# A change to a kernel

A Trainium2 kernel in raw Bass. Each change is traced through the code before it is run; then its result is given, and at the end why.

## The inputs

From the reference program:

~~~python
D_MODEL = 1024
BATCH = 1
SEQ = 256
DEPTH = 2
EPS = 1e-6
MIX_W = 512
N_BRANCH = 4
A_HEADS = 4
A_V_DIM = MIX_W // A_HEADS
A_QK_DIM = A_V_DIM // 2
ATTN_Q_BLOCK = 128
B_HEADS = 4
B_HEAD_DIM = MIX_W // B_HEADS
MOBA_BLOCK = 256
MOBA_TOPK = 3
MOBA_Q_CHUNK = 16
C_WIDTH = MIX_W
C_GROUPS = 8
C_GROUP_DIM = C_WIDTH // C_GROUPS
C_CONV = 4
LRU_C = 8.0
D_HEADS = 4
D_HEAD_DIM = MIX_W // D_HEADS
D_CONV = 4
DELTA_CHUNK = 64
IN_SIZES = (MIX_W, MIX_W, MIX_W,
            MIX_W, MIX_W, MIX_W,
            C_WIDTH, C_WIDTH,
            MIX_W, MIX_W, MIX_W, MIX_W,
            D_HEADS, D_HEADS)
IN_COLS = sum(IN_SIZES)
FFN_DENSE = 2816
N_EXPERTS = 8
TOP_K = 2
FFN_EXPERT = 3584
N_DENSE = (DEPTH + 1) // 2
N_MOE = DEPTH // 2
kernel_name = "hybrid_gated_parallel_mixers_moe"
~~~

The reference program's inputs, by name, type and shape:

~~~text
x: float32 [1, 256, 1024]
norm_mix: float32 [2, 1024]
norm_ffn: float32 [2, 1024]
norm_final: float32 [1024]
w_in: float32 [2, 1024, 6152]
lam_q1: float32 [2, 64]
lam_k1: float32 [2, 64]
lam_q2: float32 [2, 64]
lam_k2: float32 [2, 64]
a_subln: float32 [2, 128]
c_conv_w: float32 [2, 4, 512]
c_conv_b: float32 [2, 512]
c_w_a: float32 [2, 8, 64, 64]
c_b_a: float32 [2, 8, 64]
c_w_x: float32 [2, 8, 64, 64]
c_b_x: float32 [2, 8, 64]
c_lambda: float32 [2, 512]
d_conv_w: float32 [2, 4, 1536]
d_A_log: float32 [2, 4]
d_dt_bias: float32 [2, 4]
d_norm: float32 [2, 128]
w_gate: float32 [2, 1024, 4, 1024]
b_gate: float32 [2, 4, 1024]
w_branch: float32 [2, 4, 512, 1024]
w_out: float32 [2, 1024, 1024]
ffn_w1: float32 [1, 1024, 2816]
ffn_w3: float32 [1, 1024, 2816]
ffn_w2: float32 [1, 2816, 1024]
router: float32 [1, 1024, 8]
moe_w1: float32 [1, 8, 1024, 3584]
moe_w3: float32 [1, 8, 1024, 3584]
moe_w2: float32 [1, 8, 3584, 1024]
~~~

## The kernel

This version passes the check below. Parts that the changes do not touch are left out, as marked.

~~~python
import math
from contextlib import ExitStack
import concourse.bass as bass
from concourse import mybir
F32 = mybir.dt.float32
F32R = mybir.dt.float32r
I32 = mybir.dt.int32
ALU = mybir.AluOpType
ACT = mybir.ActivationFunctionType
AX = mybir.AxisListType.X
P = 128
LAYERS, SEQ, DM = 2, 256, 1024
TT = SEQ // P
KD = DM // P
MIX = 512
# ... lines 16 to 19 left out
UC = 256
UNIT = KD * UC
MIX_SLOTS, FFN_SLOTS = 2, 6
NEG = -1.0e30
LRU_C = 8.0
EXPERTS, TOP_K = 8, 2
FFN, FFE = 2816, 3584
CHUNK = UC
DENSE_CHUNKS, MOE_CHUNKS = FFN // CHUNK, FFE // CHUNK
OVERFLOWS = (TOP_K * SEQ) // (P + 1)
PASSES = EXPERTS + OVERFLOWS
# ... lines 31 to 36 left out
C_IDENT, C_ONES, C_TRI, C_TRIX, C_CAUSAL, C_NEGT = 0, 128, 256, 384, 512, 768
# ... lines 38 to 41 left out
C_COLS = C_HALF + 32
# ... lines 43 to 52 left out
class Order:
    def __init__(self, eng, own):
        self.eng, self.own, self.count, self.open = eng, own, {}, []
    def run(self, ins, sem=None):
        sem = self.own if sem is None else sem
        ins.then_inc(sem, 1)
        self.count[sem.name] = self.count.get(sem.name, 0) + 1
        if sem not in self.open:
            self.open.append(sem)
    def settle(self):
        for sem in self.open:
            self.eng.wait_ge(sem, self.count[sem.name])
        self.open = []
    def step(self, ins, sem=None):
        self.run(ins, sem)
        self.settle()
def mixer_schedule():
# ... lines 70 to 93 left out
    out += chain + attn + [("stage", 0)]
    for j in range(BRANCHES * 4):
        out.append(("branch", j))
        if j % 4 == 0 and j < 12:
# ... lines 98 to 107 stand in the diff
    return last
def hybrid_trunk(nc, x, consts, params, cdiag, mix_units, dense_units, moe_units, norm_final, out):
    with ExitStack() as ctx:
        def sb(name, shape, dt=F32):
            return ctx.enter_context(nc.sbuf_tensor(name, shape, dt))
# ... lines 113 to 117 left out
        con = sb("con", [P, C_COLS])
        par = sb("par", [P, P_COLS])
        h = sb("h", [P, TT, DM])
        raw = [sb(f"raw{i}", [P, UNIT])[:, :] for i in range(MIX_SLOTS)]
        w_hi = [sb(f"w_hi{i}", [P, UNIT])[:, :].bitcast(F32R) for i in range(2)]
# ... lines 123 to 128 stand in the diff
        work_c = sb("work_c", [P, 6, NB, SEQ])
        work_d = sb("work_d", [P, 12 * (SEQ + 3)])
        work_e = sb("work_e", [P, 3, NB * SEQ])
        dcv = sb("dcv", [P, 12, SEQ])
        zt = sb("zt", [P, TT, MIX])
        dexp = sb("dexp", [P, TT, HEADS, P])
        sm = sb("sm", [P, 2, 2, SEQ])
        wT = sb("wT", [P, 2, SEQ])
        def in_gates(b0, b1):
            return gates[:, b0:b1, :].rearrange("p k t -> p (k t)")
        xs = in_gates(0, 8).rearrange("p (a d) -> p a d", a=TT)
# ... lines 140 to 142 left out
        cpad = in_gates(24, 29)[:, 0:NB * (SEQ + 3)].rearrange("p (b t) -> p b t", b=NB)
        dtmp, dusel = (in_gates(b, b + 4).rearrange("p (t h d) -> p t h d", t=TT, h=HEADS) for b in (24, 28))
        ot = zt[:, :, :].rearrange("p t (h d) -> p t h d", h=HEADS)
        banks_all = ctx.enter_context(nc.psum_tensor("banks_all", [P, 8, 512], F32))
        psum = [banks_all[:, i, :] for i in range(8)]
        ident = con[:, C_IDENT:C_IDENT + P]
        ones = con[:, C_ONES:C_ONES + P]
        tri = con[:, C_TRI:C_TRI + P]
        trix = con[:, C_TRIX:C_TRIX + P]
# ... lines 152 to 162 left out
        def heads_of(view):
            return view.rearrange("p (t h d) -> p t h d", t=TT, h=HEADS)
# ... lines 165 to 174 left out
        oT = [view.rearrange("p (b t) -> p b t", b=NB) if view is not None else oT_c[:, :, :]
              for view in (work_e[:, 0, :], work_e[:, 1, :], None, work_e[:, 2, :])]
        staged = [(x_hi[:, 0:NB, :], x_lo[:, 0:NB, :]),
                  tuple(v.rearrange("p (b t) -> p b t", b=NB) for v in (st_hi, st_lo))]
        ffn_raw = raw + [work_c[:, 2 * i:2 * i + 2, :, :].rearrange("p a b t -> p (a b t)") for i in range(3)]
        ffn_raw += [dcv[:, 0:8, :].rearrange("p b t -> p (b t)")]
# ... lines 181 to 186 stand in the diff
        xsel = in_gates(16, 20).rearrange("p (k s) -> p k s", k=KD)
        yexp = in_gates(20, 24)
        at = [0]
        def cols(n):
# ... lines 191 to 203 left out
        def cols2(n):
            at2[0] += n
            return work_d[:, at2[0] - n:at2[0]]
        lg, eq, one1, one2, pick, gsel, member, vslot = (cols2(16) for _ in range(8))
# ... lines 208 to 216 stand in the diff
            sp_arg sp_exp c_conv_ready c_gates_psum c_tanh c_a_t c_coef c_sqrt c_gelu_arg c_gelu_tanh
            ba_psum ba_cols ba_act dg_ready
            d_conv_ready d_tanh_ready d_silu_ready d_tok_psum d_tok_ready d_ss_ready d_rs_ready
            d_unit_ready d_back_psum d_T_ready d_cum_psum d_gcum_ready d_args_ready d_exp_ready d_ub_ready
            d_kk_psum d_u_ready d_xy_init dusel_ready inv_p_psum inv_p_ready inv_x_psum xy_ready
            r0_ready v0_psum v0_ready s_psum s_ready ks_psum ks_taken r1_ready v1_psum v1_ready
            o_psum o_ss_ready o_rs_ready z_tanh d_out_ready d_oT_psum
            at_s_psum at_s_taken at_max_ready at_exp_ready at_w_ready at_t_psum at_t_ready at_o_psum
# ... lines 225 to 230 stand in the diff
        for name in names.split():
            S[name] = sem(name)
        slot_loaded = [sem(f"slot_loaded{i}") for i in range(FFN_SLOTS)]
        def clear_semaphores():
            nums = sorted(s.num for s in sem_list)
            assert nums == list(range(nums[0], nums[-1] + 1))
            with nc.Block() as block:
                @block.sync
                def _(sp):
                    sp.sem_clear(range(nums[0], nums[-1] + 1))
        with nc.Block() as block:
            @block.sync
            def _(sp):
                sp.dma_start(con[:, :], consts).then_inc(S["in_loaded"], 16)
                sp.dma_start(h[:, :, :], x.rearrange("(t p) d -> p t d", p=P)).then_inc(S["in_loaded"], 16)
                sp.wait_ge(S["in_loaded"], 32)
        clear_semaphores()
        def norm_act(act, o):
            for t in range(TT):
                o.run(act.activation(in_gates(8, 12), h[:, t, :], ACT.Square,
                                     scale=DM ** -0.5, accum_out=ss[:, t:t + 1]), S["sumsq_ready"])
                o.settle()
        def pool_rsqrt(pool, o, n, scale, eps, ready):
# ... lines 254 to 279 left out
        def norm_split_act(act, o):
            for t in range(TT):
                for q in range(2):
                    act.wait_ge(S["xraw_ready"], 2 * t + q + 1)
                    cut = (slice(None), slice(4 * q, 4 * q + 4), slice(t * P, (t + 1) * P))
                    o.run(act.activation(x_hi[cut], xraw[cut], ACT.Copy), S["x_hi_ready"])
        def norm_split_dve(dve, o):
            for t in range(TT):
                for q in range(2):
                    dve.wait_ge(S["x_hi_ready"], 2 * t + q + 1)
                    dve.wait_ge(S["xraw_ready"], 2 * t + q + 1)
                    cut = (slice(None), slice(4 * q, 4 * q + 4), slice(t * P, (t + 1) * P))
                    o.run(dve.tensor_tensor(x_lo[cut], xraw[cut], x_hi[cut].bitcast(F32), ALU.subtract),
                          S["x_lo_ready"])
        def softplus_dve(dve, o, n, sem_arg, sem_exp, count):
# ... lines 295 to 297 left out
            dve.wait_ge(sem_exp, count)
# ... lines 299 to 313 left out
        def mixer_block(layer):
            with nc.Block() as block:
                @block.sync
                def _(sp):
# ... lines 318 to 321 left out
                    for u in range(MIX_UNITS):
                        if u >= MIX_SLOTS:
                            sp.wait_ge(S["unit_lo"], 2 * (u - MIX_SLOTS) + 2)
                        sp.dma_start(raw[u % MIX_SLOTS],
                                     mix_units[bass.ds(layer, 1), u, :, :].rearrange("l p c -> p (l c)")
                                     ).then_inc(slot_loaded[u % MIX_SLOTS], 16)
                @block.tensor
                def _(pe):
                    def unit(u, k):
                        return [w[u % 2].rearrange("p (k c) -> p k c", k=k) for w in (w_hi, w_lo)]
                    def proj(j):
# ... lines 333 to 339 left out
                        if U_Z <= u < U_A or u in (16, 17, 22, 23):
                            def operands(a, b, k):
                                return x[b][:, k, f * P:(f + 1) * P], w[a][:, k, :]
                        else:
                            def operands(a, b, k):
# ... lines 345 to 563 left out
                def _(act):
# ... lines 565 to 567 left out
                    def split_hi(half):
                        u, f = divmod(half, 2)
                        if u < MIX_UNITS:
                            if u >= 2:
                                act.wait_ge(S["unit_done"], u - 1)
                            act.wait_ge(slot_loaded[u % MIX_SLOTS], 16 * (u // MIX_SLOTS + 1))
                            cut = (slice(None), slice(f * UNIT // 2, (f + 1) * UNIT // 2))
                            copy(w_hi[u % 2][cut], raw[u % MIX_SLOTS][cut], S["unit_hi"])
# ... lines 576 to 587 left out
                    def proj(j):
# ... lines 589 to 614 left out
                        else:
                            for f in range(2):
                                b = 2 * (u - U_GATE) + f
                                ins = act.activation(gates[:, b, :], bank[:, f, :], ACT.Tanh,
# ... lines 619 to 653 left out
                    def d_tok(part):
                        if part == 0:
                            d_tanh(2)
                        for n in ((0, 1, 2, 3), (4, 5))[part]:
# ... lines 658 to 660 left out
                            copy((qtok, ktok, vtok)[g][:, t], hb(psum[3 + n % 5]), S["d_tok_ready"],
                                 scale=0.5 if g == 2 else 1.0)
# ... lines 663 to 774 left out
                def _(dve):
                    o = Order(dve, S["dve_own"])
                    TMPD = dtmp
                    def split_lo(half):
                        u, f = divmod(half, 2)
                        if u < MIX_UNITS:
                            dve.wait_ge(S["unit_hi"], half + 1)
                            cut = (slice(None), slice(f * UNIT // 2, (f + 1) * UNIT // 2))
                            o.run(dve.tensor_tensor(w_lo[u % 2][cut], raw[u % MIX_SLOTS][cut],
                                                    w_hi[u % 2][cut].bitcast(F32),
                                                    ALU.subtract), S["unit_lo"])
# ... lines 786 to 813 left out
                    def conv(dst, src, w, n0, n1, bias, ready):
                        for tap in range(TAPS):
                            for b in range(n0, n1):
                                col = w[:, b * TAPS + tap:b * TAPS + tap + 1]
                                if tap == 0 and bias is None:
                                    ins = dve.tensor_scalar(dst[:, b, :], src[:, b, 0:SEQ], col, None, ALU.mult)
                                elif tap == 0:
                                    ins = dve.tensor_scalar(dst[:, b, :], src[:, b, 0:SEQ], col, bias[:, b:b + 1],
                                                            ALU.mult, ALU.add)
                                else:
                                    ins = dve.scalar_tensor_tensor(dst[:, b, :], src[:, b, tap:tap + SEQ], col,
# ... lines 825 to 976 left out
                    def at_s(i):
# ... lines 978 to 988 left out
                        scale = (64 if b == 0 else P) ** -0.5
# ... lines 990 to 1013 left out
                    def at_oT(b):
# ... lines 1015 to 1026 left out
                        else:
                            o.settle()
                            dve.sem_inc(S["a_out_ready"], 1)
# ... lines 1030 to 1082 left out
        AHEAD = 2
        def over_chunks(eng, n, step):
            with eng.Fori(0, n // 2) as j:
                step(2 * j, 0, j)
                step(2 * j + 1, 1, j)
            if n % 2:
                step(n - 1, 0, n // 2)
        def load_chunk(sp, source, base, base_half):
            def step(c, half, j):
                sp.wait_ge(S["h13_psum"], base + c + 1)
                for i in range(2):
                    sp.dma_start(ffn_raw[3 * half + i], source(3 * c + i)).then_inc(slot_loaded[3 * half + i], 16)
                sp.wait_ge(S["w2_used"], base + c + 1)
                sp.dma_start(ffn_raw[3 * half + 2], source(3 * c + 2)).then_inc(slot_loaded[3 * half + 2], 16)
            return step
        def pe_chunks(pe, n, base, base_half, xT, width, product):
            def up(c, half, j):
                pe.wait_ge(S["f_hT_ready"], base + c + 1)
                for i in range(2):
                    pe.wait_ge(slot_loaded[3 * half + i], (base_half + j + 1) * 16)
                    w = ffn_raw[3 * half + i].rearrange("p (k c) -> p k c", k=KD)
                    for f in range(2):
                        for k in range(KD):
                            last = pe.matmul(psum[2 * half + i][:, f * width:(f + 1) * width],
                                             w[:, k, f * P:(f + 1) * P], xT[:, k, :], start=(k == 0),
                                             stop=(k == KD - 1))
                last.then_inc(S["h13_psum"], 1)
            def down(c, half, j, first=False, final=False):
                pe.wait_ge(S["f_hT_ready"], base + c + AHEAD + 1)
                pe.wait_ge(slot_loaded[3 * half + 2], (base_half + j + 1) * 16)
                w = ffn_raw[3 * half + 2].rearrange("p (f c) -> p f c", f=2)
                for f in range(2):
                    last = product(hT[half][:, f * width:(f + 1) * width], w[:, f, :], first and f == 0,
                                   final and f == 1)
                last.then_inc(S["w2_used"], 1)
            up(0, 0, 0)
            up(1, 1, 0)
            down(0, 0, 0, first=True)
            with pe.Fori(0, (n - 2) // 2) as j:
                up(2 * j + 2, 0, j + 1)
                down(2 * j + 1, 1, j)
                up(2 * j + 3, 1, j + 1)
                down(2 * j + 2, 0, j + 1)
            if n % 2:
                up(n - 1, 0, n // 2)
                down(n - 2, 1, n // 2 - 1)
                down(n - 1, 0, n // 2, final=True)
            else:
                down(n - 1, 1, n // 2 - 1, final=True)
        def act_chunk(act, base, width):
            def step(c, half, j):
                act.wait_ge(S["h13_psum"], base + c + AHEAD + 1)
                act.wait_ge(S["f_hT_ready"], base + c + 1)
                act.activation(fth[half][:, 0:2 * width], psum[2 * half][:, 0:2 * width], ACT.Tanh,
                               scale=0.5).then_inc(S["f_tanh"], 1)
            return step
        def dve_chunk(dve, base, width):
            def step(c, half, j):
                n = 2 * width
                dve.wait_ge(S["f_tanh"], base + c + 1)
                dve.scalar_tensor_tensor(fs[half][:, 0:n], fth[half][:, 0:n], 1.0, psum[2 * half][:, 0:n],
                                         ALU.add, ALU.mult).then_inc(S["f_h_ready"], 1)
                dve.wait_ge(S["w2_used"], base + c + 1)
                dve.wait_ge(S["f_h_ready"], base + c + 1)
                dve.tensor_tensor(hT[half][:, 0:n], fs[half][:, 0:n], psum[2 * half + 1][:, 0:n],
                                  ALU.mult).then_inc(S["f_hT_ready"], 1)
            return step
        def dense_block():
            with nc.Block() as block:
                @block.sync
                def _(sp):
                    over_chunks(sp, DENSE_CHUNKS, load_chunk(
                        sp, lambda u: dense_units[bass.ds(u, 1), :, :].rearrange("l p c -> p (l c)"), 0, 0))
                    sp.wait_ge(S["w2_used"], DENSE_CHUNKS + AHEAD)
                @block.tensor
                def _(pe):
                    pe.sem_inc(S["h13_psum"], AHEAD)
                    pe.sem_inc(S["w2_used"], AHEAD)
                    norm_pe(pe)
                    pe.wait_ge(S["xraw_ready"], 4)
                    def product(lhsT, w, first, final):
                        for t in range(TT):
                            for n in range(2):
                                last = pe.matmul(psum[4 + 2 * t + n][:, :], lhsT[:, t * P:(t + 1) * P],
                                                 w[:, n * 512:(n + 1) * 512], start=first, stop=final)
                        return last
                    pe_chunks(pe, DENSE_CHUNKS, 0, 0, xraw, SEQ, product)
                @block.scalar
                def _(act):
                    norm_act(act, Order(act, S["act_own"]))
                    over_chunks(act, DENSE_CHUNKS, act_chunk(act, 0, SEQ))
# ... lines 1174 to 1177 left out
                def _(dve):
                    o = Order(dve, S["dve_own"])
                    dve.sem_inc(S["f_hT_ready"], AHEAD)
                    norm_dve(dve, o, par_of("norm_ffn"))
                    over_chunks(dve, DENSE_CHUNKS, dve_chunk(dve, 0, SEQ))
                    dve.wait_ge(S["w2_used"], DENSE_CHUNKS + AHEAD)
                    for t in range(TT):
                        for n in range(2):
                            v = h[:, t, n * 512:(n + 1) * 512]
# ... lines 1187 to 1210 stand in the diff
                    for t in range(TT):
                        for k in range(KD):
                            last = pe.matmul(psum[0][:, 8 * t:8 * t + 8], xraw[:, k, t * P:(t + 1) * P], r[:, k, :],
                                             start=(k == 0), stop=(k == KD - 1))
                    last.then_inc(S["rt_psum"], 1)
                    pe.wait_ge(S["rt_member"], 1)
                    m = member.rearrange("p (t e) -> p t e", t=TT)
                    pe.matmul(psum[1][:, 0:8], trix, m[:, 0, :], start=True, stop=True)
                    pe.matmul(psum[1][:, 8:16], ones, m[:, 0, :], start=True, stop=False)
                    pe.matmul(psum[1][:, 8:16], trix, m[:, 1, :], start=False, stop=True)
# ... lines 1221 to 1284 stand in the diff
                    erev = con[:, C_EREV:C_EREV + EXPERTS]
                    def te(c):
                        return c.rearrange("p (t e) -> p t e", t=TT)
                    def each_t(row):
                        return row.unsqueeze(1).to_broadcast([P, TT, EXPERTS])
                    def each_e(c):
                        return c.unsqueeze(2).to_broadcast([P, TT, EXPERTS])
                    def best(src, value, chosen):
                        o.step(dve.tensor_reduce(value, te(src), AX, ALU.max))
                        o.step(dve.tensor_tensor(te(eq), te(src), each_e(value), ALU.is_equal))
                        o.step(dve.tensor_tensor(te(eq), te(eq), each_t(erev), ALU.mult))
                        o.step(dve.tensor_reduce(fi, te(eq), AX, ALU.max))
                        o.step(dve.tensor_tensor(te(chosen), each_t(erev), each_e(fi), ALU.is_equal))
# ... lines 1298 to 1303 left out
                    o.step(dve.tensor_tensor(dm, m1, m0, ALU.subtract), S["rt_arg"])
# ... lines 1305 to 1314 left out
                    o.step(dve.tensor_scalar(over, psum[1][:, 16:24], float(P), None, ALU.is_gt))
                    o.step(dve.memset(onesE, 1.0))
                    o.step(dve.tensor_tensor_scan(incl, onesE, over, 0.0, ALU.mult, ALU.add))
                    o.step(dve.tensor_tensor(pos, incl, over, ALU.subtract))
                    so = slot_of.rearrange("p (t q) -> p t q", t=TT)
                    go = gate_of.rearrange("p (t q) -> p t q", t=TT)
# ... lines 1321 to 1327 stand in the diff
                        o.step(dve.scalar_tensor_tensor(sq, pos, float(q), over, ALU.is_equal, ALU.mult))
                        o.step(dve.tensor_tensor(tmp8, sq, eidx, ALU.mult))
                        o.step(dve.tensor_reduce(table[:, EXPERTS + q:EXPERTS + q + 1], tmp8, AX, ALU.add))
                        for src, dst, shift in ((vslot, so, -float(P)), (gsel, go, 0.0)):
                            o.step(dve.tensor_tensor(te(pick), te(src), each_t(sq), ALU.mult))
                            o.step(dve.tensor_reduce(fi, te(pick), AX, ALU.add))
# ... lines 1334 to 1366 stand in the diff
            with nc.If(layer < 1):
                dense_block()
            with nc.Else():
                moe_block()
            clear_semaphores()
        with nc.Block() as block:
            gain_row = raw[0][:, 0:DM]
            @block.sync
            def _(sp):
                sp.dma_start(gain_row, norm_final).then_inc(S["in_loaded"], 16)
                for t in range(TT):
                    sp.wait_ge(S["xs_ready"], t + 1)
                    sp.dma_start(out[t * P:(t + 1) * P, :], xs[:, t, :]).then_inc(S["out_stored"], 16)
                sp.wait_ge(S["out_stored"], TT * 16)
# ... lines 1381 to 1477 left out
~~~

## The check

Each version is built for the chip and then run in the instruction-level simulator with its race detector on. The run must end, and the outputs must be finite and agree with the reference within bounds. A version can fail by a data race, a semaphore race, a deadlock, NaN or inf, wrong values, a read of memory that it has not written, or a refusal by the build. The simulator fills memory that was never written with NaN and refuses most reads of bytes that still belong to an earlier tile.

## Change 1, to the kernel above

~~~diff
--- before.py
+++ after.py
@@ -98,10 +98,10 @@
             out.append(("stage", j // 4 + 1))
     out += [("out", j) for j in range(DM // UC)]
     return out
-def product3(pe, out, operands, n, hi_ready=None, lo_ready=None, count=0):
+def product3(pe, out, operands, n, hi_ready=None, lo_ready=None, count=None):
     for i, (a, b) in enumerate(((0, 0), (0, 1), (1, 0))):
         for k in range(n):
-            if k % (n // 2) == 0 and b == 0 and count:
+            if k % (n // 2) == 0 and b == 0 and count is not None:
                 pe.wait_ge(lo_ready if a else hi_ready, count + k // (n // 2))
             lhsT, rhs = operands(a, b, k)
             last = pe.matmul(out, lhsT, rhs, start=(i == 0 and k == 0), stop=(i == 2 and k == n - 1))
@@ -123,6 +123,8 @@
         w_lo = [sb(f"w_lo{i}", [P, UNIT])[:, :].bitcast(F32R) for i in range(2)]
         x_hi, x_lo = (sb(n, [P, KD, SEQ])[:, :, :].bitcast(F32R) for n in ("x_hi", "x_lo"))
         st_hi, st_lo = (sb(n, [P, 4 * SEQ])[:, :].bitcast(F32R) for n in ("st_hi", "st_lo"))
+        ht_hi, ht_lo = ([v[:, i * CHUNK:(i + 1) * CHUNK].bitcast(F32R) for i in range(2)]
+                        for v in (sb("ht_hi", [P, 2 * CHUNK]), sb("ht_lo", [P, 2 * CHUNK])))
         small = sb("small", [P, 512])
         gates = sb("gates", [P, BRANCHES * KD, SEQ])
         oT_c = sb("oT_c", [P, NB, SEQ])
@@ -181,6 +183,10 @@
         hT = [dexp[:, :, :, :].rearrange("p t h d -> p (t h d)")[:, i * 512:(i + 1) * 512] for i in range(2)]
         fth = [in_gates(28, 32)[:, i * 512:(i + 1) * 512] for i in range(2)]
         fs = [in_gates(24, 28)[:, i * 512:(i + 1) * 512] for i in range(2)]
+        hf = [zt[:, i, 0:CHUNK] for i in range(2)]
+        w_parts = [(w_hi[0], w_lo[0]), (w_hi[1], w_lo[1]),
+                   tuple(v.rearrange("p k t -> p (k t)") for v in (x_hi, x_lo))]
+        xsel_hi, xsel_lo = (v.rearrange("p (k s) -> p k s", k=KD) for v in (st_hi, st_lo))
         sel = sm[:, 0, :, 0:P]
         selg = sm[:, 1, :, 0:P]
         selgT = wT[:, 0, :]
@@ -208,9 +214,9 @@
         m0, m1, dm, em, p0, p1, fi = (cols2(2) for _ in range(7))
         cnt, over, pos, incl, tmp8, onesE = (cols2(EXPERTS) for _ in range(6))
         selq = cols2(OVERFLOWS * EXPERTS)
-        slot_of, gate_of = cols2(TT * PASSES), cols2(TT * PASSES)
-        table = cols2(PASSES + 1)
-        table_i = sb("table_i", [P, PASSES + 1], I32)
+        slot_of, gate_of = cols2(TT * (PASSES + 1)), cols2(TT * (PASSES + 1))
+        table = cols2(PASSES + 2)
+        table_i = sb("table_i", [P, PASSES + 2], I32)
         names = """in_loaded small_loaded act_own dve_own pool_own
             sumsq_ready rstd_ready xs_ready xT_psum xraw_ready x_hi_ready x_lo_ready
             unit_hi unit_lo unit_done proj_evac st_hi_ready st_lo_ready acc_hi_ready acc_lo_ready
@@ -225,6 +231,8 @@
             at_o_taken a_ss_ready a_rs_ready a_out_ready at_oT_psum lam_arg lam_exp
             c_out_ready oA_ready oB_ready oD_ready br_psum br_taken acc_ready out_psum
             h13_psum f_tanh f_h_ready f_hT_ready y_psum w13_used w2_used f_out_taken
+            h1_psum h3_psum hT_psum f_s_ready f_hi_ready f_lo_ready
+            w1_hi w1_lo w3_hi w3_lo w2_hi w2_lo xsel_ready xsel_hi_ready xsel_lo_ready
             rt_psum rt_arg rt_exp rt_member rank_psum table_ready
             sel_ready gather_psum gather_ready selT_psum selT_ready y_ready scat_psum scat_taken out_stored"""
         S = {}
@@ -1187,24 +1195,41 @@
                             o.run(dve.scalar_tensor_tensor(v, psum[4 + 2 * t + n][:, :], 0.5, v, ALU.mult, ALU.add))
                     o.settle()
         def moe_block():
-            n_passes = PASSES
+            n = MOE_CHUNKS
+            kinds = ("w1", "w3", "w2")
+            def half_of(view, f):
+                return view[:, f * UNIT // 2:(f + 1) * UNIT // 2]
             with nc.Block() as block:
                 @block.sync
                 def _(sp):
+                    def load(row, i, slot):
+                        sp.dma_start(ffn_raw[2 * i + slot], moe_units[row, :, :].rearrange("l p c -> p (l c)")
+                                     ).then_inc(slot_loaded[2 * i + slot], 16)
+                    def load_chunk_of(expert, c, q, slot):
+                        for i, kind in enumerate(kinds):
+                            sp.wait_ge(S[kind + "_lo"], 2 * q - 2)
+                            load(bass.ds((expert * n + c) * 3 + i, 1), i, slot)
+                    for c in range(2):
+                        for i in range(3):
+                            load(slice(3 * c + i, 3 * c + i + 1), i, c)
                     sp.wait_ge(S["table_ready"], 1)
-                    total = sp.value_load(table_i[0:1, PASSES:PASSES + 1], min_val=EXPERTS, max_val=PASSES)
-                    with sp.Fori(0, n_passes) as p:
+                    total = sp.value_load(table_i[0:1, PASSES + 1:PASSES + 2], min_val=EXPERTS, max_val=PASSES)
+                    with sp.Fori(0, PASSES) as p:
                         expert = sp.value_load(table_i[0:1, bass.ds(p, 1)], min_val=0, max_val=EXPERTS - 1)
+                        after = sp.value_load(table_i[0:1, bass.ds(p + 1, 1)], min_val=0, max_val=EXPERTS - 1)
                         with sp.If(p < total):
-                            over_chunks(sp, MOE_CHUNKS, load_chunk(
-                                sp, lambda u: moe_units[bass.ds(expert * (3 * MOE_CHUNKS) + u, 1), :, :]
-                                .rearrange("l p c -> p (l c)"), p * MOE_CHUNKS, p * (MOE_CHUNKS // 2)))
+                            with sp.Fori(0, (n - 2) // 2) as j:
+                                for k in range(2):
+                                    load_chunk_of(expert, 2 * j + 2 + k, p * n + 2 * j + 2 + k, k)
+                            for k in range(2):
+                                load_chunk_of(after, k, p * n + n + k, k)
                         with sp.Else():
                             sp.nop()
+                    for slot in slot_loaded:
+                        sp.wait_ge(slot, total * (n // 2 * 16) + 16)
                 @block.tensor
                 def _(pe):
-                    pe.sem_inc(S["h13_psum"], AHEAD)
-                    pe.sem_inc(S["w2_used"], AHEAD)
+                    pe.sem_inc(S["w2_used"], 1)
                     norm_pe(pe)
                     pe.wait_ge(S["xraw_ready"], 4)
                     r = par_of("router").rearrange("p (k e) -> p k e", k=KD)
@@ -1221,64 +1246,159 @@
                     pe.matmul(psum[1][:, 16:24], ones, m[:, 0, :], start=True, stop=False)
                     pe.matmul(psum[1][:, 16:24], ones, m[:, 1, :], start=False, stop=True).then_inc(S["rank_psum"], 1)
                     pe.wait_ge(S["table_ready"], 1)
-                    total = pe.value_load(table_i[0:1, PASSES:PASSES + 1], min_val=EXPERTS, max_val=PASSES)
-                    with pe.Fori(0, n_passes) as p:
+                    total = pe.value_load(table_i[0:1, PASSES + 1:PASSES + 2], min_val=EXPERTS, max_val=PASSES)
+                    def gather(p):
+                        for k in range(KD):
+                            for t in range(TT):
+                                last = pe.matmul(psum[6 + k // 4][:, (k % 4) * P:(k % 4 + 1) * P],
+                                                 xs[:, t, k * P:(k + 1) * P], sel[:, t, :], start=(t == 0),
+                                                 stop=(t == TT - 1))
+                        last.then_inc(S["gather_psum"], 1)
+                    def scatter(t, p):
+                        pe.wait_ge(S["y_ready"], p * 2 + 2)
+                        pe.wait_ge(S["selT_ready"], p + 1)
+                        pe.wait_ge(S["scat_taken"], p * 4 + 2 * t + 2)
+                        for m in range(2):
+                            last = pe.matmul(psum[6 + m][:, :], selgT[:, t * P:(t + 1) * P],
+                                             yexp[:, m * 512:(m + 1) * 512], start=True, stop=True)
+                        last.then_inc(S["scat_psum"], 1)
+                    def up(i, par_, q):
+                        w = [v.rearrange("p (k c) -> p k c", k=KD) for v in w_parts[i]]
+                        x = (xsel_hi, xsel_lo)
+                        product3(pe, psum[par_][:, i * CHUNK:(i + 1) * CHUNK],
+                                 lambda a, b, k: (x[b][:, k, :], w[a][:, k, :]), KD,
+                                 S[kinds[i] + "_hi"], S[kinds[i] + "_lo"], q * 2 + 1
+                                 ).then_inc(S[("h1_psum", "h3_psum")[i]], 1)
+                    def turn(par_, q):
+                        pe.wait_ge(S["f_h_ready"], q + 1)
+                        for f in range(2):
+                            last = pe.transpose(psum[2 + par_][:, f * P:(f + 1) * P], hf[par_][:, f * P:(f + 1) * P],
+                                                ident)
+                        last.then_inc(S["hT_psum"], 1)
+                    def down(par_, q, first=False, final=False):
+                        w = [v.rearrange("p (f c) -> p f c", f=2) for v in w_parts[2]]
+                        x = (ht_hi[par_], ht_lo[par_])
+                        pe.wait_ge(S["f_lo_ready"], q + 1)
+                        for i, (a, b) in enumerate(((0, 0), (0, 1), (1, 0))):
+                            for f in range(2):
+                                if b == 0:
+                                    pe.wait_ge(S["w2_lo" if a else "w2_hi"], q * 2 + f + 1)
+                                for m in range(2):
+                                    last = pe.matmul(psum[4 + m][:, :], x[b][:, f * P:(f + 1) * P],
+                                                     w[a][:, f, m * 512:(m + 1) * 512],
+                                                     start=first and i == 0 and f == 0, stop=final and i == 2 and f == 1)
+                        last.then_inc(S["w2_used"], 1)
+                    def step(par_, q):
+                        up(0, par_, q)
+                        turn(1 - par_, q - 1)
+                        up(1, par_, q)
+                        down(1 - par_, q - 1)
+                    pe.wait_ge(S["sel_ready"], 1)
+                    gather(0)
+                    with pe.Fori(0, PASSES) as p:
                         with pe.If(p < total):
-                            pe.wait_ge(S["sel_ready"], p + 1)
-                            pe.wait_ge(S["scat_taken"], p * 4 + 4)
-                            for k in range(KD):
-                                for t in range(TT):
-                                    last = pe.matmul(psum[6 + k // 4][:, (k % 4) * P:(k % 4 + 1) * P],
-                                                     xs[:, t, k * P:(k + 1) * P], sel[:, t, :], start=(t == 0),
-                                                     stop=(t == TT - 1))
-                            last.then_inc(S["gather_psum"], 1)
+                            q0 = p * n
+                            pe.wait_ge(S["xsel_lo_ready"], p * 2 + 2)
+                            up(0, 0, q0)
+                            scatter(0, p)
+                            up(1, 0, q0)
+                            scatter(1, p)
+                            up(0, 1, q0 + 1)
+                            turn(0, q0)
+                            pe.wait_ge(S["scat_taken"], p * 4 + 6)
                             for t in range(TT):
-                                last = pe.transpose(psum[4][:, t * P:(t + 1) * P], selg[:, t, :], ident)
+                                last = pe.transpose(psum[6][:, t * P:(t + 1) * P], selg[:, t, :], ident)
                             last.then_inc(S["selT_psum"], 1)
-                            pe.wait_ge(S["gather_ready"], p * 2 + 2)
-                            pe.wait_ge(S["selT_ready"], p + 1)
-                            def product(lhsT, w, first, final):
-                                for n in range(2):
-                                    last = pe.matmul(psum[4 + n][:, :], lhsT, w[:, n * 512:(n + 1) * 512],
-                                                     start=first, stop=final)
-                                return last
-                            pe_chunks(pe, MOE_CHUNKS, p * MOE_CHUNKS, p * (MOE_CHUNKS // 2), xsel, P, product)
-                            pe.wait_ge(S["y_ready"], p * 2 + 2)
-                            for t in range(TT):
-                                if t == 1:
-                                    pe.wait_ge(S["scat_taken"], p * 4 + 6)
-                                for n in range(2):
-                                    last = pe.matmul(psum[6 + n][:, :], selgT[:, t * P:(t + 1) * P],
-                                                     yexp[:, n * 512:(n + 1) * 512], start=True, stop=True)
-                                last.then_inc(S["scat_psum"], 1)
+                            up(1, 1, q0 + 1)
+                            down(0, q0, first=True)
+                            with pe.Fori(0, (n - 2) // 2) as j:
+                                for k in range(2):
+                                    step(k, q0 + 2 * j + 2 + k)
+                            pe.wait_ge(S["sel_ready"], p + 2)
+                            pe.wait_ge(S["selT_ready"], p + 2)
+                            gather(p + 1)
+                            turn(1, q0 + n - 1)
+                            down(1, q0 + n - 1, final=True)
                         with pe.Else():
                             pe.nop()
+                    for t in range(TT):
+                        scatter(t, total)
                 @block.scalar
                 def _(act):
                     norm_act(act, Order(act, S["act_own"]))
+                    def split_hi(i, q, slot, loads):
+                        act.wait_ge(slot_loaded[2 * i + slot], loads * 16)
+                        for f in range(2):
+                            act.activation(half_of(w_parts[i][0], f), half_of(ffn_raw[2 * i + slot], f),
+                                           ACT.Copy).then_inc(S[kinds[i] + "_hi"], 1)
+                    for i in range(2):
+                        split_hi(i, 0, 0, 1)
+                    for m in range(2):
+                        act.activation(yexp[:, m * 512:(m + 1) * 512], con[:, 0:512], ACT.Copy,
+                                       scale=0.0).then_inc(S["y_ready"], 1)
+                    act.activation(selgT, con[:, 0:SEQ], ACT.Copy, scale=0.0).then_inc(S["selT_ready"], 1)
                     act.wait_ge(S["rt_arg"], 1)
                     act.activation(em, dm, ACT.Exp).then_inc(S["rt_exp"], 1)
                     act.wait_ge(S["table_ready"], 1)
-                    total = act.value_load(table_i[0:1, PASSES:PASSES + 1], min_val=EXPERTS, max_val=PASSES)
-                    with act.Fori(0, n_passes) as p:
+                    total = act.value_load(table_i[0:1, PASSES + 1:PASSES + 2], min_val=EXPERTS, max_val=PASSES)
+                    def xsel_split(p):
+                        for m in range(2):
+                            act.wait_ge(S["xsel_ready"], p * 2 + m + 1)
+                            act.activation(xsel_hi[:, 4 * m:4 * m + 4, :], xsel[:, 4 * m:4 * m + 4, :],
+                                           ACT.Copy).then_inc(S["xsel_hi_ready"], 1)
+                    def hidden_hi(par_, q):
+                        act.wait_ge(S["hT_psum"], q + 1)
+                        act.activation(ht_hi[par_], psum[2 + par_][:, 0:CHUNK], ACT.Copy).then_inc(S["f_hi_ready"], 1)
+                    def step(par_, q, pairs, first=False, p=None):
+                        act.wait_ge(S["h1_psum"], q + 1)
+                        act.activation(fth[par_][:, 0:CHUNK], psum[par_][:, 0:CHUNK], ACT.Tanh,
+                                       scale=0.5).then_inc(S["f_tanh"], 1)
+                        if not first:
+                            hidden_hi(1 - par_, q - 1)
+                        split_hi(0, q + 1, 1 - par_, pairs + 1 + par_)
+                        act.wait_ge(S["h3_psum"], q + 1)
+                        split_hi(1, q + 1, 1 - par_, pairs + 1 + par_)
+                        act.wait_ge(S["w2_used"], q + 1)
+                        split_hi(2, q, par_, pairs + 1)
+                    xsel_split(0)
+                    with act.Fori(0, PASSES) as p:
                         with act.If(p < total):
+                            q0, pairs = p * n, p * (n // 2)
+                            step(0, q0, pairs, first=True)
+                            step(1, q0 + 1, pairs)
                             act.wait_ge(S["selT_psum"], p + 1)
-                            act.activation(selgT, psum[4][:, 0:SEQ], ACT.Copy).then_inc(S["selT_ready"], 1)
-                            over_chunks(act, MOE_CHUNKS, act_chunk(act, p * MOE_CHUNKS, P))
-                            act.wait_ge(S["w2_used"], p * MOE_CHUNKS + MOE_CHUNKS + AHEAD)
-                            for n in range(2):
-                                act.activation(yexp[:, n * 512:(n + 1) * 512], psum[4 + n][:, :],
+                            act.activation(selgT, psum[6][:, 0:SEQ], ACT.Copy).then_inc(S["selT_ready"], 1)
+                            with act.Fori(0, (n - 2) // 2) as j:
+                                for k in range(2):
+                                    step(k, q0 + 2 * j + 2 + k, pairs + j + 1)
+                            hidden_hi(1, q0 + n - 1)
+                            xsel_split(p + 1)
+                            act.wait_ge(S["w2_used"], q0 + n + 1)
+                            for m in range(2):
+                                act.activation(yexp[:, m * 512:(m + 1) * 512], psum[4 + m][:, :],
                                                ACT.Copy).then_inc(S["y_ready"], 1)
                         with act.Else():
                             act.nop()
                 @block.gpsimd
                 def _(pool):
                     norm_pool(pool, Order(pool, S["pool_own"]))
+                    pool.wait_ge(S["table_ready"], 1)
+                    total = pool.value_load(table_i[0:1, PASSES + 1:PASSES + 2], min_val=EXPERTS, max_val=PASSES)
+                    with pool.Fori(0, PASSES) as p:
+                        with pool.If(p < total):
+                            with pool.Fori(0, n // 2) as j:
+                                for k in range(2):
+                                    for f in range(2):
+                                        pool.wait_ge(S["w2_hi"], (p * n + 2 * j + k) * 2 + f + 1)
+                                        pool.tensor_tensor(half_of(w_parts[2][1], f), half_of(ffn_raw[4 + k], f),
+                                                           half_of(w_parts[2][0], f).bitcast(F32),
+                                                           ALU.subtract).then_inc(S["w2_lo"], 1)
+                        with pool.Else():
+                            pool.nop()
                 @block.vector
                 def _(dve):
                     o = Order(dve, S["dve_own"])
-                    dve.sem_inc(S["f_hT_ready"], AHEAD)
-                    dve.sem_inc(S["scat_taken"], 4)
+                    dve.sem_inc(S["scat_taken"], 2)
                     norm_dve(dve, o, par_of("norm_ffn"))
                     o.settle()
                     eidx = con[:, C_EIDX:C_EIDX + EXPERTS]
@@ -1321,7 +1441,10 @@
                     o.run(dve.tensor_copy(so[:, :, 0:EXPERTS], te(vslot)))
                     o.run(dve.tensor_copy(go[:, :, 0:EXPERTS], te(gsel)))
                     o.run(dve.tensor_copy(table[:, 0:EXPERTS], eidx))
-                    o.run(dve.tensor_scalar(table[:, PASSES:PASSES + 1], incl[:, EXPERTS - 1:EXPERTS], float(EXPERTS),
+                    o.run(dve.memset(so[:, :, PASSES:PASSES + 1], -1.0))
+                    o.run(dve.memset(go[:, :, PASSES:PASSES + 1], 0.0))
+                    o.run(dve.memset(table[:, PASSES:PASSES + 1], 0.0))
+                    o.run(dve.tensor_scalar(table[:, PASSES + 1:PASSES + 2], incl[:, EXPERTS - 1:EXPERTS], float(EXPERTS),
                                             None, ALU.add))
                     for q in range(OVERFLOWS):
                         sq = selq[:, q * EXPERTS:(q + 1) * EXPERTS]
@@ -1334,33 +1457,85 @@
                             o.step(dve.tensor_scalar(dst[:, :, EXPERTS + q], fi, shift, None, ALU.add))
                     o.settle()
                     o.step(dve.tensor_copy(table_i[:, :], table), S["table_ready"])
-                    total = dve.value_load(table_i[0:1, PASSES:PASSES + 1], min_val=EXPERTS, max_val=PASSES)
+                    total = dve.value_load(table_i[0:1, PASSES + 1:PASSES + 2], min_val=EXPERTS, max_val=PASSES)
                     iota = con[:, C_IOTA:C_IOTA + P]
                     gain = par_of("norm_ffn")
-                    with dve.Fori(0, n_passes) as p:
+                    def select(p):
+                        for t in range(TT):
+                            dve.tensor_scalar(sel[:, t, :], iota, so[:, t, bass.ds(p, 1)], None, ALU.is_equal)
+                        for t in range(TT):
+                            ins = dve.tensor_scalar(selg[:, t, :], iota, so[:, t, bass.ds(p, 1)],
+                                                    go[:, t, bass.ds(p, 1)], ALU.is_equal, ALU.mult)
+                        ins.then_inc(S["sel_ready"], 1)
+                    def xsel_gain(p):
+                        dve.wait_ge(S["gather_psum"], p + 1)
+                        for m in range(2):
+                            dve.tensor_tensor(xsel[:, 4 * m:4 * m + 4, :],
+                                              psum[6 + m][:, :].rearrange("p (k s) -> p k s", k=4),
+                                              gain[:, 4 * m:4 * m + 4].unsqueeze(2).to_broadcast([P, 4, P]),
+                                              ALU.mult).then_inc(S["xsel_ready"], 1)
+                    def xsel_split(p):
+                        for m in range(2):
+                            dve.wait_ge(S["xsel_hi_ready"], p * 2 + m + 1)
+                            cut = (slice(None), slice(4 * m, 4 * m + 4), slice(None))
+                            dve.tensor_tensor(xsel_lo[cut], xsel[cut], xsel_hi[cut].bitcast(F32),
+                                              ALU.subtract).then_inc(S["xsel_lo_ready"], 1)
+                    def split_lo(i, q, slot):
+                        for f in range(2):
+                            dve.wait_ge(S[kinds[i] + "_hi"], q * 2 + f + 1)
+                            dve.tensor_tensor(half_of(w_parts[i][1], f), half_of(ffn_raw[2 * i + slot], f),
+                                              half_of(w_parts[i][0], f).bitcast(F32),
+                                              ALU.subtract).then_inc(S[kinds[i] + "_lo"], 1)
+                    def hidden_lo(par_, q):
+                        dve.wait_ge(S["f_hi_ready"], q + 1)
+                        dve.tensor_tensor(ht_lo[par_], psum[2 + par_][:, 0:CHUNK], ht_hi[par_].bitcast(F32),
+                                          ALU.subtract).then_inc(S["f_lo_ready"], 1)
+                    def scatter_add(t, p):
+                        dve.wait_ge(S["scat_psum"], p * 2 + t + 1)
+                        for m in range(2):
+                            v = h[:, t, m * 512:(m + 1) * 512]
+                            dve.scalar_tensor_tensor(v, psum[6 + m][:, :], 0.5, v, ALU.mult,
+                                                     ALU.add).then_inc(S["scat_taken"], 1)
+                    def step(par_, q, first_pass=None):
+                        dve.wait_ge(S["f_tanh"], q + 1)
+                        dve.scalar_tensor_tensor(fs[par_][:, 0:CHUNK], fth[par_][:, 0:CHUNK], 1.0,
+                                                 psum[par_][:, 0:CHUNK], ALU.add, ALU.mult
+                                                 ).then_inc(S["f_s_ready"], 1)
+                        if first_pass is None:
+                            hidden_lo(1 - par_, q - 1)
+                        split_lo(0, q + 1, 1 - par_)
+                        if first_pass is not None:
+                            scatter_add(0, first_pass)
+                        dve.wait_ge(S["h3_psum"], q + 1)
+                        dve.wait_ge(S["f_s_ready"], q + 1)
+                        dve.tensor_tensor(hf[par_], fs[par_][:, 0:CHUNK], psum[par_][:, CHUNK:2 * CHUNK],
+                                          ALU.mult).then_inc(S["f_h_ready"], 1)
+                        split_lo(1, q + 1, 1 - par_)
+                        if first_pass is not None:
+                            scatter_add(1, first_pass)
+                    select(0)
+                    for i in range(2):
+                        split_lo(i, 0, 0)
+                    xsel_gain(0)
+                    xsel_split(0)
+                    with dve.Fori(0, PASSES) as p:
                         with dve.If(p < total):
-                            for t in range(TT):
-                                dve.tensor_scalar(sel[:, t, :], iota, so[:, t, bass.ds(p, 1)], None, ALU.is_equal)
-                            for t in range(TT):
-                                ins = dve.tensor_scalar(selg[:, t, :], iota, so[:, t, bass.ds(p, 1)],
-                                                        go[:, t, bass.ds(p, 1)], ALU.is_equal, ALU.mult)
-                            ins.then_inc(S["sel_ready"], 1)
+                            q0 = p * n
+                            step(0, q0, first_pass=p)
+                            step(1, q0 + 1)
                             dve.wait_ge(S["gather_psum"], p + 1)
-                            for q in range(2):
-                                dve.tensor_tensor(xsel[:, 4 * q:4 * q + 4, :],
-                                                  psum[6 + q][:, :].rearrange("p (k s) -> p k s", k=4),
-                                                  gain[:, 4 * q:4 * q + 4].unsqueeze(2).to_broadcast([P, 4, P]),
-                                                  ALU.mult).then_inc(S["gather_ready"], 1)
-                            over_chunks(dve, MOE_CHUNKS, dve_chunk(dve, p * MOE_CHUNKS, P))
-                            dve.wait_ge(S["scat_taken"], p * 4 + 4)
-                            for t in range(TT):
-                                dve.wait_ge(S["scat_psum"], p * 2 + t + 1)
-                                for n in range(2):
-                                    v = h[:, t, n * 512:(n + 1) * 512]
-                                    dve.scalar_tensor_tensor(v, psum[6 + n][:, :], 0.5, v, ALU.mult,
-                                                             ALU.add).then_inc(S["scat_taken"], 1)
+                            dve.wait_ge(S["selT_psum"], p + 1)
+                            select(p + 1)
+                            with dve.Fori(0, (n - 2) // 2) as j:
+                                for k in range(2):
+                                    step(k, q0 + 2 * j + 2 + k)
+                            xsel_gain(p + 1)
+                            hidden_lo(1, q0 + n - 1)
+                            xsel_split(p + 1)
                         with dve.Else():
                             dve.nop()
+                    for t in range(TT):
+                        scatter_add(t, total)
         with nc.Fori(0, LAYERS) as layer:
             mixer_block(layer)
             clear_semaphores()
~~~

### Trace

1. Hunks in order.
- `product3`: default `count=None`, test `count is not None`.
- New SBUF `ht_hi`, `ht_lo`, each [P, 512] fp32.
- Views: `hf` on `zt`; `w_parts` on `w_hi/w_lo` and `x_hi/x_lo`; `xsel_hi/lo` on `st_hi/st_lo`.
- `slot_of`, `gate_of` and `table` widen by one pass; `table_i` becomes 13 wide.
- 15 new semaphore names.
- `moe_block` is rewritten on every queue: SP preloads; PE uses banks 0/1 (h1 and h3), 2/3 (hT), 4/5 (y), 6/7 (gather, selT, scatter); ACT and DVE split hi/lo; Pool splits w2 lo; scatter is deferred by one pass.

2. Does the `product3` test alter other callers? A caller that omits `count` gets None and skips, as with 0 before. Whether an unseen caller passes a literal 0 cannot be seen in the left-out lines. The new caller passes `q * 2 + 1` and gets waits at k=0 and k=4: hi at 2q+1 and 2q+2, then lo likewise at i=2.

3. Tables: OVERFLOWS = 512 // 129 = 3 and PASSES = 11. `so` has 12 columns per t; `select(p + 1)` reaches column 11, filled by the -1.0 memset. An unused overflow column holds 0 - 128, which matches no iota entry. `table` columns 0..7, 8..10, 11 and 12 are all written before `tensor_copy(table_i...)`. `after` reads index p+1, at most 11, and gets 0 there. These bounds hold.

4. SP loads: n = 14. The preload gives each of six slots one load; each pass gives 6 + 1. The final wait, `total * (n // 2 * 16) + 16`, matches. A load for q waits `_lo` at 2q-2, meaning chunk q-2 has been split, so the slot is free and one load at a time counts on its semaphore. For q=2 the value is 2. In the last inner trip, ACT `step(1, q0+13, 7p+6)` asks slot 0 for 7p+8 loads; the supply is 1 + 7(p+1). They agree.

5. Single-buffered weights: can w1 of q+1 overwrite w1 of q early? ACT splits it after `h1_psum >= q+1`, hence after `up(0, q)`, and that group had waited for the lo split. w3 follows `h3_psum`. w2 follows `w2_used >= q+1`, which with PE's initial 1 means `down(q-1)` is done; Pool waits for `w2_hi`. Pool's operands are all SBUF, so its lack of PSUM access does not matter. Closed by those waits.

6. Deferred scatter: `scat_taken` starts at 2. `scatter(0, p)` needs 4p+2, `scatter(1, p)` 4p+4, the selg transposes 4p+6; each is met by the preceding `scatter_add`. `y_ready` starts with two zero writes and `selT_ready` with one, so pass 0 adds zero (con columns 0..511 hold the named constant matrices, scaled by 0.0). After the loop, `scatter(t, total)` needs `y_ready` 2·total+2 and `selT_ready` total+1, both supplied. Counts agree.

7. Is there a deadlock? At a middle q, PE runs up(0,q), turn(q-1), up(1,q), down(q-1). turn needs `f_h_ready` q, from DVE's previous step. down needs `f_lo_ready` q, from DVE after `f_tanh` q+1 and ACT's `hidden_hi(q-1)`. ACT's `w2_used >= q+1` then follows down(q-1). At the first chunk, DVE's `scatter_add(0)` needs scatter(0), issued right after up(0,0), and `h3_psum` follows without needing `scatter_add(1)`. At the pass end, gather(p+1) needs `select(p+1)`, done after q0+1. No cycle is found.

8. Buffer reuse: `hf[par]` at q is written after `h3_psum` q+1; PE issued that group after turn(q-2), and the Trainium skill's TensorE page states that matmuls start and complete in program order. `ht_hi` at q follows turn(q), itself after down(q-2). `xsel_hi` of p+1 follows the last `h3_psum`. `xsel` to `xsel_lo` is ordered through ACT's hi semaphore. No overlap in bytes is seen.

9. PSUM by bank. `up` writes `psum[par_][:, i * CHUNK:(i + 1) * CHUNK]`: w1 takes columns 0..255 and w3 columns 256..511, which is 512 fp32 or 2 KiB, one bank for both. The second group's start flag clears bits, not data; the first group is finished, so its values survive.

10. Who reads that bank while w3 is written? At q=2, `up(0, 0, 2)` ends and raises `h1_psum` to 3. ACT then runs `act.activation(fth[par_][:, 0:CHUNK], psum[par_][:, 0:CHUNK], ACT.Tanh` after only `act.wait_ge(S["h1_psum"], q + 1)`. DVE next reads the same columns for `fs`, waiting only for `f_tanh`. PE meanwhile does `turn(1, 1)` (wait `f_h_ready` 2) and then `up(1, 0, 2)` into bank 0.

11. Does any wait keep up(1) behind these reads? Its waits are `w3_hi` and `w3_lo` for chunk 2. ACT makes `w3_hi` in step q-1, before the tanh of q; DVE makes `w3_lo` at the end of its step q-1, also before `fs` of q. `f_h_ready` q belongs to q-1. None of them is downstream of `f_tanh` q+1 or `f_s_ready` q+1. PE's write of bank 0 and ACT's or DVE's read of bank 0 are therefore unordered, over all four quadrants. At q0 the same holds: only scatter(0, p) lies between, waiting for nothing from this tanh.

12. Are disjoint columns enough? The Trainium skill's PSUM page says no: TensorE writing and another engine reading one bank and quadrant raises `PSUM_COLLISION` even at disjoint columns, and readers get wrong data. Ordering must be by bank. The replaced code had w1 and w3 in `psum[2 * half + i]`, with ACT waiting on one `h13_psum` after both, so it had no such overlap.

13. Other banks: 2/3 are read by ACT, then DVE under `f_hi_ready`, and rewritten after down's `f_lo_ready`. 4/5 are evacuated before scatter's `y_ready` wait, ahead of the next first down. 6/7 are closed by `xsel_lo_ready`, `scat_taken` and `selT_ready`, and for the scatter after the loop by `y_ready`. Only banks 0/1 are open.

14. Space: 4 KiB more for the ht pair; con, par and other sizes are partly left out, so no total can be formed. Fifteen more semaphores are added.

15. Weighing: loads, counts, scatter bookkeeping and queue order hold. The fault is the shared bank of h1 and h3: PE can begin w3 as soon as w1 signals, just when ACT begins tanh. It recurs in every chunk. Byte ranges are disjoint, so a detector that compares only bytes would let it through; that is the doubt left. The forecast is a PSUM bank conflict reported as a data race in the first MoE pass.

Verdict before the run: it fails with a data race (chance of passing: 36 in 100).

### Result

The version failed with a data race.

~~~text
PsumBankConflict: PSUM bank conflict (core 0): Activation READ(banks_all) and the earlier PE WRITE(banks_all) both use PSUM bank 0, partitions 0-31, and nothing orders them: the earlier instruction is PE instruction #6338 and engine Activation is only synchronized with PE instructions through #6321.
Prior Instruction I-6651 :  PE Matmult out=[dt.float32@banks_all_set+256:[[4096, 128], [1, 256]]] in=[dt.float32r@w_hi1_set+1536:[[2048, 128], [1, 256]], dt.float32r@st_lo_set+768:[[1024, 128], [1, 128]]] start_tensor_calc=False stop_tensor_calc=False tile_size=(128, 128) tile_position=(0, 0) 
Current Instruction I-7066 : ACT Activation wait:S[h1_psum]>=R[Activation_tmp_7063] out=[dt.float32@gates_set+7168:[[8192, 128], [1, 256]]] in=[dt.float32@banks_all_set:[[4096, 128], [1, 256]], 0, 0.5, 0] func=ActivationFunctionType.Tanh  update:S[f_tanh]++1
~~~

## Trying a fix

Steps 9 to 12 found this: I-6651 (PE #6338) multiplies `w_hi1` by `st_lo` into `banks_all` +256, the w3 half of bank 0; I-7066, the tanh, reads its w1 half, with Activation synchronized only through PE #6321.

~~~diff
--- before.py
+++ after.py
@@ -1266,5 +1266,5 @@
                         w = [v.rearrange("p (k c) -> p k c", k=KD) for v in w_parts[i]]
                         x = (xsel_hi, xsel_lo)
-                        product3(pe, psum[par_][:, i * CHUNK:(i + 1) * CHUNK],
+                        product3(pe, psum[i][:, par_ * CHUNK:(par_ + 1) * CHUNK],
                                  lambda a, b, k: (x[b][:, k, :], w[a][:, k, :]), KD,
                                  S[kinds[i] + "_hi"], S[kinds[i] + "_lo"], q * 2 + 1
@@ -1352,5 +1352,5 @@
                     def step(par_, q, pairs, first=False, p=None):
                         act.wait_ge(S["h1_psum"], q + 1)
-                        act.activation(fth[par_][:, 0:CHUNK], psum[par_][:, 0:CHUNK], ACT.Tanh,
+                        act.activation(fth[par_][:, 0:CHUNK], psum[0][:, par_ * CHUNK:(par_ + 1) * CHUNK], ACT.Tanh,
                                        scale=0.5).then_inc(S["f_tanh"], 1)
                         if not first:
@@ -1500,5 +1500,5 @@
                         dve.wait_ge(S["f_tanh"], q + 1)
                         dve.scalar_tensor_tensor(fs[par_][:, 0:CHUNK], fth[par_][:, 0:CHUNK], 1.0,
-                                                 psum[par_][:, 0:CHUNK], ALU.add, ALU.mult
+                                                 psum[0][:, par_ * CHUNK:(par_ + 1) * CHUNK], ALU.add, ALU.mult
                                                  ).then_inc(S["f_s_ready"], 1)
                         if first_pass is None:
@@ -1509,5 +1509,5 @@
                         dve.wait_ge(S["h3_psum"], q + 1)
                         dve.wait_ge(S["f_s_ready"], q + 1)
-                        dve.tensor_tensor(hf[par_], fs[par_][:, 0:CHUNK], psum[par_][:, CHUNK:2 * CHUNK],
+                        dve.tensor_tensor(hf[par_], fs[par_][:, 0:CHUNK], psum[1][:, par_ * CHUNK:(par_ + 1) * CHUNK],
                                           ALU.mult).then_inc(S["f_h_ready"], 1)
                         split_lo(1, q + 1, 1 - par_)
~~~

Bank 0 now holds only h1, bank 1 only h3. `up(0)` of q+1 follows `down(q-1)`, whose `f_lo_ready` comes after `fs` of q; at q0+1 `scatter(1, p)` supplies this through `scat_taken`. `up(1)` of q+1 follows `turn(q)`, hence the read of h3. No wait, count or space is added. The risk is a hidden later fault, or a detector that denies DVE queue order. Chance of passing: 85 in 100.

The patched version passed the check.

The run confirms that the patch cures the fault; it was not run on a chip. No wait is added, and PE's w3 product may still overlap the tanh, so no overlap is given up. "Bank 0 now holds only h1, bank 1 only h3" is true of the chunks alone: the router writes `psum[0][:, 8 * t:8 * t + 8]` and the rank matmuls write `psum[1]` earlier.

## Why change 1 failed

The rule, by bank and quadrant, comes from the PSUM page of the Trainium skill and agrees with the message: a PE write and another engine's read of one bank and quadrant need an order. Before the change, w1 and w3 had separate banks and ACT waited for both groups.

A run on a chip could go wrong too: the page reports `PSUM_COLLISION` and wrong reads even at disjoint columns (this kernel not run there).

The trace in hindsight. Steps 10 to 12 decided it and hold. Recounts agree: 15 names, `table_i` 13 wide, 7p+8 loads asked and supplied, and `scat_taken` at 4p+2, 4p+4 and 4p+6. The DVE read of `fs`, also named unordered, is not in the message; in the patched version the next h1 write follows it through `f_lo_ready` or `scat_taken`. The doubt in step 15 about a detector that "compares only bytes" is settled: the checker goes by bank. "The first MoE pass" is not confirmed by the message. Step 2 leaves unseen callers open, and step 14 forms no space total.

To carry over. When a change packs two matmul results into one PSUM bank, check that every read of the first by another engine is ordered either before the second group's matmuls or after them, wherever both use the same quadrant; disjoint columns do not separate engines in a bank and quadrant.
